# A change to a kernel

A Trainium2 kernel in raw Bass. Each change is traced through the code before it is run; then its result is given, and at the end why.

## The inputs

From the reference program:

~~~python
D_MODEL = 1024
BATCH = 1
SEQ = 512
DEPTH = 1
MIX_WIDTH = D_MODEL
N_BRANCH = 3
CONV_A_K = 3
CONF_K = 31
CHUNK = 128
SGU_HEADS = 8
SGU_HEAD_DIM = MIX_WIDTH // SGU_HEADS
D_FF = 4 * D_MODEL
EPS = 1e-6
IN_COLS = 3 * MIX_WIDTH + 2 * MIX_WIDTH + 2 * MIX_WIDTH + N_BRANCH * D_MODEL
SPLITS = tuple(int(s) for s in np.cumsum([MIX_WIDTH] * 7 + [D_MODEL] * 2))
kernel_name = "hybrid_conv_sgu_gated_block"
_drawn_inputs = setup_inputs
def setup_inputs(seed: int = 0) -> dict:
    key = jax.random.key(seed)
    ks = jax.random.split(key, 24)
    n = jax.random.normal
    f32 = jnp.float32
    def gain(k, shape):
        return 1.0 + 0.05 * n(k, shape, f32)
    return {
        "x": n(ks[0], (BATCH, SEQ, D_MODEL), f32),
        "norm_mix_pre": gain(ks[1], (DEPTH, D_MODEL)),
        "norm_mix_post": gain(ks[2], (DEPTH, D_MODEL)),
        "norm_ffn_pre": gain(ks[3], (DEPTH, D_MODEL)),
        "norm_ffn_post": gain(ks[4], (DEPTH, D_MODEL)),
        "w_in": n(ks[5], (DEPTH, D_MODEL, IN_COLS), f32) * D_MODEL ** -0.5,
        "conv_a_w": n(ks[6], (DEPTH, CONV_A_K, MIX_WIDTH), f32) * CONV_A_K ** -0.5,
        "conf_dw_w": n(ks[7], (DEPTH, CONF_K, MIX_WIDTH), f32) * CONF_K ** -0.5,
        "conf_dw_b": 0.02 * n(ks[8], (DEPTH, MIX_WIDTH), f32),
        "conf_ln_g": gain(ks[9], (DEPTH, MIX_WIDTH)),
        "conf_ln_b": 0.02 * n(ks[10], (DEPTH, MIX_WIDTH), f32),
        "sgu_ln_g": gain(ks[11], (DEPTH, MIX_WIDTH)),
        "sgu_ln_b": 0.02 * n(ks[12], (DEPTH, MIX_WIDTH), f32),
        "sgu_ws": n(ks[13], (DEPTH, SGU_HEADS, CHUNK, CHUNK), f32) * CHUNK ** -0.5,
        "sgu_b": 1.0 + 0.1 * n(ks[14], (DEPTH, SGU_HEADS, CHUNK), f32),
        "w_branch": n(ks[15], (DEPTH, N_BRANCH, MIX_WIDTH, D_MODEL), f32) * MIX_WIDTH ** -0.5,
        "w_out": n(ks[16], (DEPTH, D_MODEL, D_MODEL), f32) * D_MODEL ** -0.5,
        "w_ff1": n(ks[17], (DEPTH, D_MODEL, D_FF), f32) * D_MODEL ** -0.5,
        "w_ff2": n(ks[18], (DEPTH, D_FF, D_MODEL), f32) * D_FF ** -0.5,
    }
def setup_inputs(seed=0):
    import zlib
    import numpy as np
    out = dict(_drawn_inputs(seed))
    spreads = {}
    factors = {'conf_dw_b': 4.471,
     'conf_ln_g': 2.931,
     'conf_ln_b': 8.0,
     'sgu_ln_g': 4.687,
     'sgu_ln_b': 8.0}
    for name, (base, spread) in spreads.items():
        noise = np.random.default_rng([zlib.crc32(name.encode()), seed]).standard_normal(out[name].shape)
        drawn = base * np.exp(spread * noise) if base else spread * noise
        out[name] = __import__('jax').numpy.asarray(drawn.astype(out[name].dtype))
    for name, factor in factors.items():
        out[name] = (out[name] * factor).astype(out[name].dtype)
    return out
~~~

## The kernel

This version passes the check below. Parts that the changes do not touch are left out, as marked.

~~~python
from contextlib import ExitStack
import concourse.bass as bass
from concourse import mybir
F32 = mybir.dt.float32
F32R = mybir.dt.float32r
ALU = mybir.AluOpType
ACT = mybir.ActivationFunctionType
P = 128
D = 1024
SEQ = 512
KT = D // P
CH = SEQ // P
HALF = D // 2
CONV_A = 3
CONF_K = 31
PAD = CONF_K - 1
QUARTERS = 4
EPS = 1e-6
ROOT_D = 32
assert ROOT_D ** 2 == D
RING = 4
RAW = 2
EARLY = 3
COL_A = 0
COL_CONF = COL_A + CONV_A
COL_CONF_B = COL_CONF + CONF_K
COL_LN_G = COL_CONF_B + 1
COL_LN_B = COL_LN_G + 1
COL_SGU_G = COL_LN_B + 1
COL_SGU_B = COL_SGU_G + 1
COLS = COL_SGU_B + 1
ROW_MIX_PRE, ROW_MIX_POST, ROW_FFN_PRE, ROW_FFN_POST = range(4)
U_V = 0
U_MIX = U_V + 2 * CH
PER_TILE = 6
U_GATE = U_MIX + PER_TILE * KT
U_OUT = U_GATE + 3 * 2 * KT
U_FF = U_OUT + KT
PER_QUARTER = 2 * KT
UNITS = U_FF + QUARTERS * PER_QUARTER
TAPS_OWN = (4, 4, 3, 4)
TAPS_NEXT = (3, 3)
N_OWN, N_NEXT = sum(TAPS_OWN), sum(TAPS_NEXT)
N_LATE = CONF_K - 1 - N_OWN - N_NEXT
BLOCKS = ((0, 0), (1, 0), (2, 0), (0, 1), (1, 1), (2, 1), (3, 0), (3, 1))
BLOCK_PIECES = ([(n, piece) for n in range(2) for piece in range(CH - 1)] +
                [(n, CH - 1) for n in range(2)] +
                [(n, piece) for n in range(2, len(BLOCKS)) for piece in range(CH)])
class Count:
    def __init__(self, first, i=None, per=0):
        self.first, self.i, self.per = first, i, per
    def plus(self, n):
        return Count(self.first + n, self.i, self.per)
    def times(self, n, more=0):
        here = n * self.first + more
        return here if self.i is None else self.i * (n * self.per) + here
    @property
    def ring(self):
        return self.first % RING
    @property
    def raw(self):
        return self.first % RAW
    def loads(self):
        here = 16 * (self.first // RAW + 1)
        return here if self.i is None else self.i * (16 * self.per // RAW) + here
def build(nc, x_d, units_d, cols_d, rows_d, ws_d, bs_d, out_d):
    with ExitStack() as ctx:
        def sb(name, shape, dt=F32):
            return ctx.enter_context(nc.sbuf_tensor(name, shape, dt))
        def sem(name):
            return ctx.enter_context(nc.semaphore(name))
        raw = sb("raw", [P, RAW, D])
        w_hi = sb("w_hi", [P, RING, D], F32R)
        w_lo = sb("w_lo", [P, RING, D], F32R)
        a_hi = sb("a_hi", [P, KT, SEQ], F32R)
        a_lo = sb("a_lo", [P, KT, SEQ], F32R)
        b_hi = sb("b_hi", [P, KT, SEQ], F32R)
        b_lo = sb("b_lo", [P, KT, SEQ], F32R)
        c_hi = sb("c_hi", [P, KT, SEQ], F32R)
        c_lo = sb("c_lo", [P, KT, SEQ], F32R)
        wide = sb("wide", [P, CH * D])
        by_token = wide[:, :].rearrange("p (c n) -> p c n", c=CH)
# ... lines 83 to 85 left out
        row = [glu_flat[:, n * D:(n + 1) * D] for n in range(3)]
# ... lines 87 to 91 left out
        v_hi = sb("v_hi", [P, CH, P], F32R)
        v_lo = sb("v_lo", [P, CH, P], F32R)
        ws_raw = sb("ws_raw", [P, 2, P])
        ws_hi = sb("ws_hi", [P, P], F32R)
        ws_lo = sb("ws_lo", [P, P], F32R)
        bs_row = sb("bs_row", [P, 2, P])
        duo = sb("duo", [P, 2, SEQ])
        th, h_copy = duo[:, 0, :], duo[:, 1, :]
        prod = sb("prod", [P, CONV_A - 1 + SEQ])
        y_a = sb("y_a", [P, SEQ])
        u_act = sb("u_act", [P, SEQ])
        y_s = sb("y_s", [P, SEQ])
# ... lines 104 to 113 left out
        rstd = sb("rstd", [P, 4 * CH])
        power = sb("power", [P, CH])
        ps = ctx.enter_context(nc.psum_tensor("ps", [P, 8, 512], F32))
        raw_loaded = [sem(f"raw_loaded{n}") for n in range(RAW)]
        x_loaded = [sem(f"x_loaded{n}") for n in range(CH)]
        x_again = sem("x_again")
        rows_loaded = sem("rows_loaded")
# ... lines 121 to 123 left out
        w_hi_ready = sem("w_hi_ready")
        w_lo_ready = sem("w_lo_ready")
        unit_done = sem("unit_done")
# ... lines 127 to 147 left out
        a_step = sem("a_step")
# ... lines 149 to 155 left out
        spatial_done = sem("spatial_done")
        u_ready = sem("u_ready")
        s_step = sem("s_step")
# ... lines 159 to 179 left out
        mixed_in = sem("mixed_in")
        wide_cleared = sem("wide_cleared")
        hidden_relu = sem("hidden_relu")
        hidden_hi = sem("hidden_hi")
        hidden_sq = sem("hidden_sq")
        hidden_lo = sem("hidden_lo")
        mlp_sum = sem("mlp_sum")
        out_weighted = sem("out_weighted")
        out_ready = sem("out_ready")
        out_stored = sem("out_stored")
        def block_whole(engine, c, half, before, first_unit):
            if c < CH - 1:
                engine.wait_ge(block_done, before + BLOCKS.index((c, half)) + 1)
            else:
                engine.wait_ge(unit_done, first_unit + CH * (half + 1))
        block = ctx.enter_context(nc.Block())
        @block.sync
        def _(sp):
            def load(unit, slot):
                sp.dma_start(raw[:, slot, :], units_d[unit]).then_inc(raw_loaded[slot], 16)
            for c in range(CH):
                sp.dma_start(resid[:, c, :], x_d[c * P:(c + 1) * P, :]).then_inc(x_loaded[c], 16)
                if c < RAW:
                    load(c, c)
            sp.dma_start(cols[:, :, :], cols_d).then_inc(cols_loaded, 16)
            with sp.Fori(1, UNITS // RAW) as i:
                for slot in range(RAW):
                    sp.wait_ge(w_lo_ready, i * RAW + (slot - RAW + 1))
                    load(i * RAW + slot, slot)
            for c in range(CH):
                for half in range(2):
                    sp.wait_ge(out_ready, 2 * c + half + 1)
                    w = slice(half * HALF, (half + 1) * HALF)
                    sp.dma_start(out_d[c * P:(c + 1) * P, w], by_token[:, c, w]).then_inc(out_stored, 16)
            sp.wait_ge(out_stored, 16 * 2 * CH)
        @block.gpsimd
        def _(pool):
# ... lines 217 to 225 left out
            def inverse_rms(n, column, halves=False):
                nonlocal steps
                pool.wait_ge(sumsq_ready, column + 1 + halves)
                other = sumsq[:, column + 1:column + 2] if halves else 0.0
                nc.gpsimd.tensor_scalar(meansq[:, n:n + 1], sumsq[:, column:column + 1], other, EPS,
                                        ALU.add, ALU.add).then_inc(meansq_step, 1)
                steps += 1
                pool.wait_ge(meansq_step, steps)
                nc.gpsimd.tensor_tensor(rstd[:, n:n + 1], meansq[:, n:n + 1], power[:, 0:1],
                                        ALU.pow).then_inc(rstd_ready, 1)
            for c in range(CH):
                inverse_rms(c, c)
            def load_spatial(j, slot):
                pool.dma_start(ws_raw[:, slot, :], ws_d[j]).then_inc(spatial_loaded[slot], 16)
                pool.dma_start(bs_row[:, slot, :],
                               bs_d[j:j + 1, :].to_broadcast([P, P])).then_inc(spatial_loaded[slot], 16)
            def mask_spatial(slot, loads):
                pool.wait_ge(spatial_loaded[slot], loads)
                nc.gpsimd.affine_select(out=ws_raw[:, slot, :], in_=ws_raw[:, slot, :],
                                        compare_op=ALU.is_ge, fill=0.0, base=0, pattern=[[1, P]],
                                        channel_multiplier=-1).then_inc(ws_masked, 1)
# ... lines 247 to 268 left out
            for j in range(1, KT):
                pool.wait_ge(squared, j + 1)
                if j > 1:
                    pool.wait_ge(sq_sum, j - 1)
                nc.gpsimd.tensor_tensor(nrm[:, 0, :], nrm[:, 0, :], nrm[:, j, :],
                                        ALU.add).then_inc(sq_sum, 1)
            for c in range(CH):
                inverse_rms(CH + 2 * c, CH + 3 * c, halves=True)
                inverse_rms(CH + 2 * c + 1, CH + 3 * c + 2)
            pool.wait_ge(turned, 4 * CH)
            nc.gpsimd.memset(wide[:, :], 0.0).then_inc(wide_cleared, 1)
            for c in range(CH):
                inverse_rms(3 * CH + c, 4 * CH + 2 * c, halves=True)
        @block.scalar
        def _(act):
            def copy_hi(dst, src, scale=1.0):
                return nc.scalar.activation(dst, src, ACT.Copy, scale=scale)
            def split_hi(u, into=None, free=True):
                act.wait_ge(raw_loaded[u.raw], u.loads())
                if free and u.first >= RING:
                    act.wait_ge(unit_done, u.times(1, 1 - RING))
                copy_hi(w_hi[:, u.ring, :] if into is None else into,
                        raw[:, u.raw, :]).then_inc(w_hi_ready, 1)
            def after(u):
                act.wait_ge(unit_done, u.times(1, 1))
            def sum_squares(n, src, dump):
                nc.scalar.activation(dump, src, ACT.Square, scale=1 / ROOT_D,
                                     accum_out=sumsq[:, n:n + 1]).then_inc(sumsq_ready, 1)
            def turned_hi(n, c, dst, banks):
                for g in range(2):
                    act.wait_ge(turned, 2 * n + g + 1)
                    copy_hi(dst[:, 4 * g:4 * g + 4, c * P:(c + 1) * P],
                            ps[:, banks + g, :].rearrange("p (k t) -> p k t", k=4)
                            ).then_inc(act_hi_ready, 1)
# ... lines 303 to 374 left out
            def gate(u, n, b):
                after(u)
                if n.first >= 2:
                    act.wait_ge(gated, n.times(1, -1))
                nc.scalar.activation(duo[:, b, :], ps[:, 2 * b, :], ACT.Tanh,
                                     scale=0.5).then_inc(gate_ready, 1)
                split_hi(u.plus(RING))
            def behind_branch(u):
                after(u.plus(1))
                split_hi(u.plus(1 + RING))
# ... lines 385 to 418 left out
            with act.Fori(0, KT // 2) as i:
                for b in range(2):
# ... lines 421 to 424 left out
                    act.wait_ge(merged_ready, j.times(1, KT + 1))
                    copy_hi(c_hi[:, j.times(1), :], merged[:, j.times(1), :], 0.5).then_inc(merged_hi, 1)
                    split_hi(u.plus(1 + RING))
            for n in range(CH):
                split_hi(Count(U_OUT + CH + n), resident(a_hi, n), free=False)
            def first_ff(units):
                for n in units:
                    act.wait_ge(unit_done, U_OUT + n + 1)
                    split_hi(Count(U_FF + n), free=False)
            for c in range(CH):
                if c == CH - 1:
                    turned_hi(CH + c - 1, c - 1, b_hi, 2 * (c - 1))
# ... lines 437 to 442 left out
                if c == CH - 1:
                    first_ff((2, 3))
                act.wait_ge(mixed_in, 4 * c + 3)
                sum_squares(CH + 3 * c + 2, resid[:, c, :].rearrange("p (b n) -> p b n", b=2),
                            ps[:, 2 * c:2 * c + 2, :])
                if c == CH - 2:
                    first_ff((0, 1))
            turned_hi(2 * CH - 1, CH - 1, b_hi, 2 * (CH - 1))
            def hidden_unit(u, n):
                after(u)
                if n.first % KT >= 2:
                    act.wait_ge(hidden_lo, n.times(1, -1))
                h = duo[:, n.first % 2, :]
                nc.scalar.activation(h, ps[:, n.first % KT, :], ACT.Relu).then_inc(hidden_relu, 1)
                act.wait_ge(hidden_relu, n.times(1, 1))
                nc.scalar.activation(a_hi[:, n.first % KT, :], h, ACT.Square).then_inc(hidden_hi, 1)
                split_hi(u.plus(RING))
            with act.Fori(0, QUARTERS - 1) as q:
                for n in range(KT):
                    hidden_unit(Count(U_FF + n, q, PER_QUARTER), Count(n, q, KT))
                for n in range(KT):
                    u = Count(U_FF + KT + n, q, PER_QUARTER)
                    after(u)
                    split_hi(u.plus(RING))
            for n in range(KT):
                hidden_unit(Count(U_FF + (QUARTERS - 1) * PER_QUARTER + n), Count((QUARTERS - 1) * KT + n))
            for n in range(CH):
                split_hi(Count(UNITS - CH + n), resident(c_hi, n), free=False)
            for c in range(CH):
                for half in range(2):
                    act.wait_ge(mlp_sum, ((QUARTERS - 1) * CH + c) * 2 + half + 1)
                    sum_squares(4 * CH + 2 * c + half, by_token[:, c, half * HALF:(half + 1) * HALF],
                                ps[:, 2 * c + half, :])
        @block.vector
        def _(dve):
            def lo(dst, src, hi, scale=None):
                if scale is None:
                    return nc.vector.tensor_tensor(dst, src, hi, ALU.subtract)
                return nc.vector.scalar_tensor_tensor(out=dst, in0=src, scalar=scale, in1=hi,
                                                      op0=ALU.mult, op1=ALU.subtract)
            def split_lo(u, into=None, hi=None):
                dve.wait_ge(w_hi_ready, u.times(1, 1))
                lo(w_lo[:, u.ring, :] if into is None else into, raw[:, u.raw, :],
                   w_hi[:, u.ring, :] if hi is None else hi).then_inc(w_lo_ready, 1)
            def after(u):
                dve.wait_ge(unit_done, u.times(1, 1))
            def turned_lo(n, c, hi, dst, banks):
                for g in range(2):
                    dve.wait_ge(act_hi_ready, 2 * n + g + 1)
                    lo(dst[:, 4 * g:4 * g + 4, c * P:(c + 1) * P],
                       ps[:, banks + g, :].rearrange("p (k t) -> p k t", k=4),
                       hi[:, 4 * g:4 * g + 4, c * P:(c + 1) * P]).then_inc(act_lo_ready, 1)
            dve.wait_ge(rows_loaded, 16)
            for c in range(CH):
# ... lines 497 to 510 left out
            def statistics(half):
                for c in range(CH):
                    dve.wait_ge(v_ready, half * CH + c + 1)
                    nc.vector.bn_stats(bn[:, c, half, :],
                                       by_token[:, c, half * HALF:(half + 1) * HALF]).then_inc(bn_ready, 1)
# ... lines 516 to 532 left out
            def conf_taps(tile, first, many, before):
                for n in range(many):
                    k = first + n
                    if not (isinstance(before(n), int) and before(n) == 0):
                        dve.wait_ge(conf_tap, before(n))
                    nc.vector.scalar_tensor_tensor(
                        out=conf[:, tile, :], in0=glu[:, tile, k:k + SEQ],
                        scalar=cols[:, tile, COL_CONF + k:COL_CONF + k + 1], in1=conf[:, tile, :],
                        op0=ALU.mult, op1=ALU.add).then_inc(conf_tap, 1)
# ... lines 542 to 545 left out
                def taps_own(step):
                    nonlocal own
                    done = own
                    own += TAPS_OWN[step]
                    conf_taps(tile, 1 + done, TAPS_OWN[step],
                              lambda n: j.times(N_OWN + N_NEXT, done + n))
                def taps_next(step):
                    nonlocal late
                    if first:
                        return
                    done = late
                    late += TAPS_NEXT[step]
                    conf_taps(j.times(1, -1), 1 + N_OWN + done, TAPS_NEXT[step],
                              lambda n: j.times(N_OWN + N_NEXT, done + n - N_NEXT))
# ... lines 560 to 696 left out
            for c in range(CH):
# ... lines 698 to 706 left out
                nc.vector.scalar_tensor_tensor(out=resid[:, c, :], in0=by_token[:, c, :],
                                               scalar=rstd[:, CH + 2 * c:CH + 2 * c + 1],
                                               in1=resid[:, c, :], op0=ALU.mult,
                                               op1=ALU.add).then_inc(mixed_in, 1)
                dve.wait_ge(mixed_in, 4 * c + 3)
                nc.vector.tensor_tensor(by_token[:, c, :], resid[:, c, :], row[1],
                                        ALU.mult).then_inc(mixed_in, 1)
                if 0 < c < CH - 1:
                    turned_lo(CH + c - 1, c - 1, b_hi, b_lo, 2 * (c - 1))
                if c == CH - 1:
                    split_lo(Count(U_FF + 2))
                dve.wait_ge(rstd_ready, CH + 2 * c + 2)
                dve.wait_ge(mixed_in, 4 * c + 4)
                nc.vector.tensor_scalar(by_token[:, c, :], by_token[:, c, :],
                                        rstd[:, CH + 2 * c + 1:CH + 2 * c + 2], None,
                                        ALU.mult).then_inc(normed, 1)
                for n in {CH - 2: (0, 1), CH - 1: (3,)}.get(c, ()):
                    split_lo(Count(U_FF + n))
            turned_lo(2 * CH - 1, CH - 1, b_hi, b_lo, 2 * (CH - 1))
            def hidden_unit(u, n):
                place = n.first % KT
                h = duo[:, n.first % 2, :]
                after(u)
                split_lo(u.plus(RING))
                dve.wait_ge(hidden_hi, n.times(1, 1))
                nc.vector.tensor_tensor(h, h, h, ALU.mult).then_inc(hidden_sq, 1)
                dve.wait_ge(hidden_sq, n.times(1, 1))
                lo(a_lo[:, place, :], h, a_hi[:, place, :]).then_inc(hidden_lo, 1)
            dve.wait_ge(wide_cleared, 1)
            with dve.Fori(0, QUARTERS - 1) as q:
                for n in range(KT):
                    hidden_unit(Count(U_FF + n, q, PER_QUARTER), Count(n, q, KT))
                for n in range(KT):
                    u = Count(U_FF + KT + n, q, PER_QUARTER)
                    after(u)
                    if n % CH == CH - 1:
                        half = n // CH
                        for c in range(CH):
                            y = by_token[:, c, half * HALF:(half + 1) * HALF]
                            nc.vector.tensor_tensor(y, y, ps[:, half * CH + c, :],
                                                    ALU.add).then_inc(mlp_sum, 1)
                    split_lo(u.plus(RING))
            for n in range(KT):
                hidden_unit(Count(U_FF + (QUARTERS - 1) * PER_QUARTER + n), Count((QUARTERS - 1) * KT + n))
            for n in range(CH):
                split_lo(Count(UNITS - CH + n), resident(c_lo, n), resident(c_hi, n))
            sums = (QUARTERS - 1) * 2 * CH
            dve.wait_ge(mlp_sum, sums)
            for c in range(CH):
                for half in range(2):
                    w = slice(half * HALF, (half + 1) * HALF)
                    block_whole(dve, c, half, len(BLOCKS) - 2, UNITS - KT)
                    nc.vector.tensor_tensor(by_token[:, c, w], by_token[:, c, w],
                                            ps[:, 2 * c + half, :], ALU.add).then_inc(mlp_sum, 1)
                    if c:
                        dve.wait_ge(out_ready, 2 * c)
                    dve.wait_ge(mlp_sum, sums + 2 * c + half + 1)
                    nc.vector.tensor_tensor(weighted[:, w], by_token[:, c, w], row[2][:, w],
                                            ALU.mult).then_inc(out_weighted, 1)
# ... lines 766 to 774 left out
        def _(pe):
            def products(bank, left_hi, left_lo, right_hi, right_lo, first, final):
                nc.tensor.matmul(ps[:, bank, :], left_hi, right_hi, start=first, stop=False)
                nc.tensor.matmul(ps[:, bank, :], left_hi, right_lo, start=False, stop=False)
                return nc.tensor.matmul(ps[:, bank, :], left_lo, right_hi, start=False, stop=final)
            def ready(u):
                pe.wait_ge(w_lo_ready, u.times(1, 1))
            def channel_unit(u, hi, low, bank, before_tile=None):
                ready(u)
                for k in range(KT):
                    if before_tile:
                        before_tile(k)
                    w = slice(k * P, (k + 1) * P)
                    mm = products(bank, w_hi[:, u.ring, w], w_lo[:, u.ring, w], hi[:, k, :], low[:, k, :],
                                  k == 0, k == KT - 1)
                mm.then_inc(unit_done, 1)
            def token_block(c, piece, hi, low, right_hi, right_lo, bank):
                for n in range(2):
                    k = 2 * piece + n
                    t, w = slice(c * P, (c + 1) * P), slice(n * HALF, (n + 1) * HALF)
                    mm = products(bank, hi[:, k, t], low[:, k, t], right_hi[:, w], right_lo[:, w],
                                  k == 0, k == KT - 1)
                return mm
            def token_unit(u, piece, half, hi, low):
                ready(u)
                for c in range(CH):
                    mm = token_block(c, piece, hi, low, w_hi[:, u.ring, :], w_lo[:, u.ring, :],
                                     half * CH + c)
                mm.then_inc(unit_done, 1)
            def turn(n, c, banks):
                pe.wait_ge(normed, n + 1)
                for g in range(2):
                    for k in range(4):
                        at = (4 * g + k) * P
                        mm = nc.tensor.transpose(ps[:, banks + g, k * P:(k + 1) * P],
                                                 by_token[:, c, at:at + P], ident[:, :])
                    mm.then_inc(turned, 1)
            def resident_products(first_unit, hi, low, second_hi, second_lo, before_piece, between):
                for n, piece in BLOCK_PIECES:
                    c, half = BLOCKS[n]
                    u = Count(first_unit + half * CH + piece)
                    if c == 0:
                        ready(u)
                        if half == 0:
                            before_piece(piece)
                    w = ((w_hi[:, u.ring, :], w_lo[:, u.ring, :]) if half == 0 else
                         (resident(second_hi, piece), resident(second_lo, piece)))
                    mm = token_block(c, piece, hi, low, *w, 2 * c + half)
                    if c == CH - 1:
                        mm.then_inc(unit_done, 1)
                    elif piece == CH - 1:
                        mm.then_inc(block_done, 1)
                    between(n, piece)
            def s_v_block(c, n):
                u = Count(U_V + n)
                return token_block(c, n, a_hi, a_lo, w_hi[:, u.ring, :], w_lo[:, u.ring, :], c)
# ... lines 831 to 862 left out
            def pair(u, hi, low, b, whole=None):
                channel_unit(u, a_hi, a_lo, 2 * b)
                if whole is not None:
                    pe.wait_ge(whole, KT)
                channel_unit(u.plus(1), hi, low, 2 * b + 1)
# ... lines 868 to 887 left out
            def turn_between(n, piece):
                for c in range(CH - 1):
                    if (n, piece) == (BLOCKS.index((c, 1)) + 2, 1):
                        turn(CH + c, c, 2 * c)
            resident_products(U_OUT, c_hi, c_lo, a_hi, a_lo,
                              lambda piece: pe.wait_ge(merged_lo, 2 * piece + 2), turn_between)
            def early_unit(u, n, tokens):
                for k in range(KT):
                    w = slice(k * P, (k + 1) * P)
                    out = ps[:, n, tokens]
                    nc.tensor.matmul(out, w_hi[:, u.ring, w], b_hi[:, k, tokens], start=k == 0, stop=False)
                    nc.tensor.matmul(out, w_hi[:, u.ring, w], b_lo[:, k, tokens], start=False, stop=False)
                    mm = nc.tensor.matmul(out, w_lo[:, u.ring, w], b_hi[:, k, tokens], start=False,
                                          stop=k == KT - 1)
                return mm
            pe.wait_ge(act_lo_ready, 4 * CH - 2)
            for n in range(EARLY):
# ... lines 905 to 907 left out
                early_unit(Count(U_FF + n), n, slice(0, (CH - 1) * P))
            pe.wait_ge(act_lo_ready, 4 * CH)
            for n in range(EARLY):
                early_unit(Count(U_FF + n), n, slice((CH - 1) * P, SEQ)).then_inc(unit_done, 1)
            def up(u, n):
                channel_unit(u, b_hi, b_lo, n)
            with pe.Fori(0, QUARTERS - 1) as q:
                for n in range(EARLY, KT):
                    up(Count(U_FF + n, q, PER_QUARTER), n)
                for n in range(KT):
                    if n < CH:
                        pe.wait_ge(hidden_lo, Count(0, q, KT).times(1, 2 * n + 2))
                    token_unit(Count(U_FF + KT + n, q, PER_QUARTER), n % CH, n // CH, a_hi, a_lo)
                for n in range(EARLY):
                    up(Count(U_FF + PER_QUARTER + n, q, PER_QUARTER), n)
            for n in range(EARLY, KT):
                up(Count(U_FF + (QUARTERS - 1) * PER_QUARTER + n), n)
            before = (QUARTERS - 1) * KT
            resident_products(UNITS - KT, a_hi, a_lo, c_hi, c_lo,
                              lambda piece: pe.wait_ge(hidden_lo, before + 2 * piece + 2),
                              lambda n, piece: None)
SILU_TILES = {5: (0,), 6: (1, 2, 3), 7: (4, 5, 6, 7)}
def resident(buffer, n):
    return buffer[:, 2 * n:2 * n + 2, :].rearrange("p k t -> p (k t)")
def kernel(x, norm_mix_pre, norm_mix_post, norm_ffn_pre, norm_ffn_post, w_in, conv_a_w, conf_dw_w,
# ... lines 933 to 937 left out
    def channel_units(w):
        return w.reshape(KT, P, -1, P).transpose(2, 1, 0, 3).reshape(-1, P, D)
    def token_units(w):
        return w.reshape(CH, 2, P, 2, HALF).transpose(3, 0, 2, 1, 4).reshape(-1, P, D)
    a_h, a_b, a_c, c_a, c_g, s_u, s_v, g_a, g_c, g_s = np.split(np.asarray(w_in)[0], 10, axis=1)
    w_branch, w_out = np.asarray(w_branch)[0], np.asarray(w_out)[0]
    w_ff1, w_ff2 = np.asarray(w_ff1)[0], np.asarray(w_ff2)[0]
    def interleave(*parts):
        return np.stack([channel_units(p) for p in parts], axis=1).reshape(-1, P, D)
    units = [token_units(s_v), interleave(c_g, c_a, a_h, a_c, a_b, s_u), interleave(g_a, w_branch[0]),
             interleave(g_s, w_branch[2]), interleave(g_c, w_branch[1]), token_units(w_out)]
    for q in range(QUARTERS):
        units += [channel_units(w_ff1[:, q * D:(q + 1) * D]), token_units(w_ff2[q * D:(q + 1) * D])]
    by_channel = np.concatenate([np.asarray(a)[0].reshape(-1, D) for a in
                                 (conv_a_w, conf_dw_w, conf_dw_b, conf_ln_g, conf_ln_b, sgu_ln_g, sgu_ln_b)])
    arrays = {
# ... lines 954 to 963 left out
    ins = [nc.dram_tensor(name, a.shape, F32, kind="ExternalInput").ap() for name, a in arrays.items()]
    out = nc.dram_tensor("y_out", (SEQ, D), F32, kind="ExternalOutput").ap()
# ... lines 966 to 969 left out
~~~

## The check

Each version is built for the chip and then run in the instruction-level simulator with its race detector on. The run must end, and the outputs must be finite and agree with the reference within bounds. A version can fail by a data race, a semaphore race, a deadlock, NaN or inf, wrong values, a read of memory that it has not written, or a refusal by the build. The simulator fills memory that was never written with NaN and refuses most reads of bytes that still belong to an earlier tile.

## Change 1, to the kernel above

~~~diff
--- before.py
+++ after.py
@@ -36,8 +36,55 @@
 U_GATE = U_MIX + PER_TILE * KT
 U_OUT = U_GATE + 3 * 2 * KT
 U_FF = U_OUT + KT
-PER_QUARTER = 2 * KT
-UNITS = U_FF + QUARTERS * PER_QUARTER
+STRASSEN = QUARTERS - 1
+PRODUCTS = {
+    3: (0, (0, 1), (1, 1), 2, ((0, 1, 1), (1, 1, 1))),
+    6: (2, (0, 0), (0, 1), 4, ((1, 1, 1),)),
+    4: (1, (1, 0), (0, 0), 6, ((0, 0, 1), (1, 0, 1))),
+    2: (5, (0, 0), None, 0, ((1, 0, -1), (1, 1, 1))),
+    1: (6, (1, 1), (0, 0), 2, ((0, 0, 1), (1, 1, 1))),
+    5: (4, (1, 1), None, 4, ((0, 0, -1), (0, 1, 1))),
+    7: (3, (1, 0), (1, 1), 6, ((0, 0, -1),)),
+}
+PIECES = ((3, 0), (6, 0), (3, 1), (6, 1), (4, 0), (2, 0), (4, 1), (2, 1),
+          (1, 0), (5, 0), (1, 1), (5, 1), (7, 0), (7, 1))
+PER_QUARTER = KT + len(PIECES)
+U_LAST = U_FF + STRASSEN * PER_QUARTER
+UNITS = U_LAST + 2 * KT
+HIDDEN_ORDER = (0, 4, 1, 5, 2, 6, 3, 7)
+SETS = len(PRODUCTS)
+NEGATED_AFTER = {0: 8, 2: 10}
+def ff_unit(q, k):
+    return U_FF + q * PER_QUARTER + k
+def piece_unit(q, n):
+    return ff_unit(q, KT + n)
+def sums_before(q, n):
+    return 2 * sum(len(PRODUCTS[p][4]) for p, h in PIECES * q + PIECES[:n] if h == 1)
+def piece_done(product):
+    return PIECES.index((product, 1)) + 1
+SLOTS = 8
+FF_SLOT = {U_FF + n: n % SLOTS for n in range(U_LAST - U_FF)}
+FF_SLOT |= {U_LAST + n: (2, 3, 6, 7, 0, 1)[n % 6] for n in range(2 * KT)}
+def earlier_in_slot(u):
+    return [v for v in range(U_FF, u) if FF_SLOT[v] == FF_SLOT[u]]
+def ff_loads(u):
+    before = U_FF // RAW if FF_SLOT[u] < RAW else 0
+    return 16 * (before + len(earlier_in_slot(u)) + 1)
+def piece_of(u):
+    if u >= U_LAST or (u - U_FF) % PER_QUARTER < KT:
+        return None
+    return PIECES[(u - U_FF) % PER_QUARTER - KT]
+def has_second(u):
+    return piece_of(u) is not None and PRODUCTS[piece_of(u)[0]][2] is not None
+def seconds(u):
+    return 16 * (sum(has_second(v) for v in earlier_in_slot(u)) + 1)
+def source(u, second=False):
+    q, k = divmod(u - U_FF, PER_QUARTER) if u < U_LAST else (STRASSEN, u - U_LAST)
+    if piece_of(u) is None:
+        return U_FF + 2 * KT * q + k
+    product, h = piece_of(u)
+    k_half, n_half = PRODUCTS[product][2 if second else 1]
+    return U_FF + 2 * KT * q + KT + CH * n_half + 2 * k_half + h
 TAPS_OWN = (4, 4, 3, 4)
 TAPS_NEXT = (3, 3)
 N_OWN, N_NEXT = sum(TAPS_OWN), sum(TAPS_NEXT)
@@ -65,17 +112,21 @@
         return here if self.i is None else self.i * (16 * self.per // RAW) + here
 def build(nc, x_d, units_d, cols_d, rows_d, ws_d, bs_d, out_d):
     with ExitStack() as ctx:
+        place = {}
         def sb(name, shape, dt=F32):
+            place[name] = -(-nc.sbuf_base // 32) * 32
             return ctx.enter_context(nc.sbuf_tensor(name, shape, dt))
+        def over(name, shape, first, skip=0, dt=F32):
+            return nc.alloc_sbuf_tensor_at(name, shape, dt, offset=place[first] + 4 * skip)
         def sem(name):
             return ctx.enter_context(nc.semaphore(name))
         raw = sb("raw", [P, RAW, D])
         w_hi = sb("w_hi", [P, RING, D], F32R)
         w_lo = sb("w_lo", [P, RING, D], F32R)
+        b_hi = sb("b_hi", [P, KT, SEQ], F32R)
+        b_lo = sb("b_lo", [P, KT, SEQ], F32R)
         a_hi = sb("a_hi", [P, KT, SEQ], F32R)
         a_lo = sb("a_lo", [P, KT, SEQ], F32R)
-        b_hi = sb("b_hi", [P, KT, SEQ], F32R)
-        b_lo = sb("b_lo", [P, KT, SEQ], F32R)
         c_hi = sb("c_hi", [P, KT, SEQ], F32R)
         c_lo = sb("c_lo", [P, KT, SEQ], F32R)
         wide = sb("wide", [P, CH * D])
@@ -95,9 +146,9 @@
         ws_hi = sb("ws_hi", [P, P], F32R)
         ws_lo = sb("ws_lo", [P, P], F32R)
         bs_row = sb("bs_row", [P, 2, P])
+        prod = sb("prod", [P, CONV_A - 1 + SEQ])
         duo = sb("duo", [P, 2, SEQ])
         th, h_copy = duo[:, 0, :], duo[:, 1, :]
-        prod = sb("prod", [P, CONV_A - 1 + SEQ])
         y_a = sb("y_a", [P, SEQ])
         u_act = sb("u_act", [P, SEQ])
         y_s = sb("y_s", [P, SEQ])
@@ -114,7 +165,17 @@
         rstd = sb("rstd", [P, 4 * CH])
         power = sb("power", [P, CH])
         ps = ctx.enter_context(nc.psum_tensor("ps", [P, 8, 512], F32))
-        raw_loaded = [sem(f"raw_loaded{n}") for n in range(RAW)]
+        set_hi = over("set_hi", [P, SETS, CH, SEQ // 2], "a_hi", dt=F32R)
+        set_lo = over("set_lo", [P, SETS, CH, SEQ // 2], "a_hi", SETS * 2 * SEQ, dt=F32R)
+        raw_c = over("raw_c", [P, 2, D], "a_hi", SETS * 4 * SEQ)
+        raw_v = over("raw_v", [P, 2, D], "v_hi")
+        combo = over("combo", [P, SETS - 2, SEQ // 2], "y_a")
+        pair = duo[:, :, :].rearrange("p j (h t) -> p (j h) t", h=2)
+        slots = [raw[:, 0, :], raw[:, 1, :], raw_v[:, 0, :], raw_v[:, 1, :],
+                 raw_c[:, 0, :], raw_c[:, 1, :], row[0], row[1]]
+        raw_loaded = [sem(f"raw_loaded{n}") for n in range(SLOTS)]
+        raw_added = [sem(f"raw_added{n}") for n in range(SLOTS)]
+        raw_negated = sem("raw_negated")
         x_loaded = [sem(f"x_loaded{n}") for n in range(CH)]
         x_again = sem("x_again")
         rows_loaded = sem("rows_loaded")
@@ -183,6 +244,10 @@
         hidden_hi = sem("hidden_hi")
         hidden_sq = sem("hidden_sq")
         hidden_lo = sem("hidden_lo")
+        pair_squared = sem("pair_squared")
+        combo_ready = sem("combo_ready")
+        set_hi_ready = sem("set_hi_ready")
+        set_lo_ready = sem("set_lo_ready")
         mlp_sum = sem("mlp_sum")
         out_weighted = sem("out_weighted")
         out_ready = sem("out_ready")
@@ -202,10 +267,25 @@
                 if c < RAW:
                     load(c, c)
             sp.dma_start(cols[:, :, :], cols_d).then_inc(cols_loaded, 16)
-            with sp.Fori(1, UNITS // RAW) as i:
+            with sp.Fori(1, U_FF // RAW) as i:
                 for slot in range(RAW):
                     sp.wait_ge(w_lo_ready, i * RAW + (slot - RAW + 1))
                     load(i * RAW + slot, slot)
+            for u in range(U_FF, UNITS):
+                slot = FF_SLOT[u]
+                if earlier_in_slot(u):
+                    sp.wait_ge(w_lo_ready, earlier_in_slot(u)[-1] + 1)
+                elif slot < 2:
+                    sp.wait_ge(w_lo_ready, u - RAW + 1)
+                elif slot < 4:
+                    sp.wait_ge(spatial_done, KT)
+                    sp.wait_ge(a_step, 3 * KT)
+                    sp.wait_ge(s_step, 3 * KT)
+                elif slot < 6:
+                    sp.wait_ge(unit_done, U_FF)
+                else:
+                    sp.wait_ge(mixed_in, 4 * CH)
+                sp.dma_start(slots[slot], units_d[source(u)]).then_inc(raw_loaded[slot], 16)
             for c in range(CH):
                 for half in range(2):
                     sp.wait_ge(out_ready, 2 * c + half + 1)
@@ -277,6 +357,20 @@
                 inverse_rms(CH + 2 * c + 1, CH + 3 * c + 2)
             pool.wait_ge(turned, 4 * CH)
             nc.gpsimd.memset(wide[:, :], 0.0).then_inc(wide_cleared, 1)
+            negated = 0
+            for q in range(STRASSEN):
+                for n, (product, h) in enumerate(PIECES):
+                    u = piece_unit(q, n)
+                    if not has_second(u):
+                        continue
+                    slot = FF_SLOT[u]
+                    if product == 1:
+                        negated += 1
+                        pool.wait_ge(raw_negated, negated)
+                    else:
+                        pool.wait_ge(raw_loaded[slot], ff_loads(u))
+                    pool.dma_start(slots[slot], units_d[source(u, second=True)],
+                                   accum_op=ALU.add).then_inc(raw_added[slot], 16)
             for c in range(CH):
                 inverse_rms(3 * CH + c, 4 * CH + 2 * c, halves=True)
         @block.scalar
@@ -289,6 +383,15 @@
                     act.wait_ge(unit_done, u.times(1, 1 - RING))
                 copy_hi(w_hi[:, u.ring, :] if into is None else into,
                         raw[:, u.raw, :]).then_inc(w_hi_ready, 1)
+            def ff_hi(u, into=None, free=True):
+                slot = FF_SLOT[u]
+                if has_second(u):
+                    act.wait_ge(raw_added[slot], seconds(u))
+                else:
+                    act.wait_ge(raw_loaded[slot], ff_loads(u))
+                if free:
+                    act.wait_ge(unit_done, u + 1 - RING)
+                copy_hi(w_hi[:, u % RING, :] if into is None else into, slots[slot]).then_inc(w_hi_ready, 1)
             def after(u):
                 act.wait_ge(unit_done, u.times(1, 1))
             def sum_squares(n, src, dump):
@@ -430,7 +533,7 @@
             def first_ff(units):
                 for n in units:
                     act.wait_ge(unit_done, U_OUT + n + 1)
-                    split_hi(Count(U_FF + n), free=False)
+                    ff_hi(U_FF + n, free=False)
             for c in range(CH):
                 if c == CH - 1:
                     turned_hi(CH + c - 1, c - 1, b_hi, 2 * (c - 1))
@@ -448,29 +551,46 @@
                 if c == CH - 2:
                     first_ff((0, 1))
             turned_hi(2 * CH - 1, CH - 1, b_hi, 2 * (CH - 1))
-            def hidden_unit(u, n):
-                after(u)
-                if n.first % KT >= 2:
-                    act.wait_ge(hidden_lo, n.times(1, -1))
-                h = duo[:, n.first % 2, :]
-                nc.scalar.activation(h, ps[:, n.first % KT, :], ACT.Relu).then_inc(hidden_relu, 1)
-                act.wait_ge(hidden_relu, n.times(1, 1))
-                nc.scalar.activation(a_hi[:, n.first % KT, :], h, ACT.Square).then_inc(hidden_hi, 1)
-                split_hi(u.plus(RING))
-            with act.Fori(0, QUARTERS - 1) as q:
-                for n in range(KT):
-                    hidden_unit(Count(U_FF + n, q, PER_QUARTER), Count(n, q, KT))
-                for n in range(KT):
-                    u = Count(U_FF + KT + n, q, PER_QUARTER)
-                    after(u)
-                    split_hi(u.plus(RING))
+            def hidden_pair(q, p):
+                n = q * CH + p
+                for e in range(2):
+                    u = ff_unit(q, 2 * p + e)
+                    act.wait_ge(unit_done, u + 1)
+                    if n:
+                        act.wait_ge(set_lo_ready, 2 * n - 1)
+                    nc.scalar.activation(duo[:, e, :], ps[:, 2 * p + e, :], ACT.Relu).then_inc(hidden_relu, 1)
+                    ff_hi(u + RING)
+                act.wait_ge(hidden_relu, 2 * n + 2)
+                nc.scalar.activation(duo[:, :, :], duo[:, :, :], ACT.Square).then_inc(pair_squared, 1)
+                act.wait_ge(pair_squared, n + 1)
+                copy_hi(set_hi[:, 0:2, p, :], pair[:, 0:4:3, :]).then_inc(set_hi_ready, 1)
+                act.wait_ge(combo_ready, 3 * n + 3)
+                copy_hi(set_hi[:, 2:SETS, p, :], combo[:, :, :]).then_inc(set_hi_ready, 1)
+            for q in range(STRASSEN):
+                for p in range(CH):
+                    hidden_pair(q, p)
+                for n in range(len(PIECES)):
+                    act.wait_ge(unit_done, piece_unit(q, n) + 1)
+                    ff_hi(piece_unit(q, n) + RING)
+                    if n in NEGATED_AFTER:
+                        u = piece_unit(q, NEGATED_AFTER[n])
+                        act.wait_ge(raw_loaded[FF_SLOT[u]], ff_loads(u))
+                        copy_hi(slots[FF_SLOT[u]], slots[FF_SLOT[u]], -1.0).then_inc(raw_negated, 1)
+            act.wait_ge(set_lo_ready, 2 * STRASSEN * CH)
             for n in range(KT):
-                hidden_unit(Count(U_FF + (QUARTERS - 1) * PER_QUARTER + n), Count((QUARTERS - 1) * KT + n))
+                act.wait_ge(unit_done, U_LAST + n + 1)
+                if n >= 2:
+                    act.wait_ge(hidden_lo, n - 1)
+                h = duo[:, n % 2, :]
+                nc.scalar.activation(h, ps[:, n, :], ACT.Relu).then_inc(hidden_relu, 1)
+                act.wait_ge(hidden_relu, STRASSEN * KT + n + 1)
+                nc.scalar.activation(a_hi[:, n, :], h, ACT.Square).then_inc(hidden_hi, 1)
+                ff_hi(U_LAST + n + RING)
             for n in range(CH):
-                split_hi(Count(UNITS - CH + n), resident(c_hi, n), free=False)
+                ff_hi(UNITS - CH + n, resident(c_hi, n), free=False)
             for c in range(CH):
                 for half in range(2):
-                    act.wait_ge(mlp_sum, ((QUARTERS - 1) * CH + c) * 2 + half + 1)
+                    act.wait_ge(mlp_sum, sums_before(STRASSEN, 0) + 2 * c + half + 1)
                     sum_squares(4 * CH + 2 * c + half, by_token[:, c, half * HALF:(half + 1) * HALF],
                                 ps[:, 2 * c + half, :])
         @block.vector
@@ -484,6 +604,10 @@
                 dve.wait_ge(w_hi_ready, u.times(1, 1))
                 lo(w_lo[:, u.ring, :] if into is None else into, raw[:, u.raw, :],
                    w_hi[:, u.ring, :] if hi is None else hi).then_inc(w_lo_ready, 1)
+            def ff_lo(u, into=None, hi=None):
+                dve.wait_ge(w_hi_ready, u + 1)
+                lo(w_lo[:, u % RING, :] if into is None else into, slots[FF_SLOT[u]],
+                   w_hi[:, u % RING, :] if hi is None else hi).then_inc(w_lo_ready, 1)
             def after(u):
                 dve.wait_ge(unit_done, u.times(1, 1))
             def turned_lo(n, c, hi, dst, banks):
@@ -714,43 +838,62 @@
                 if 0 < c < CH - 1:
                     turned_lo(CH + c - 1, c - 1, b_hi, b_lo, 2 * (c - 1))
                 if c == CH - 1:
-                    split_lo(Count(U_FF + 2))
+                    ff_lo(U_FF + 2)
                 dve.wait_ge(rstd_ready, CH + 2 * c + 2)
                 dve.wait_ge(mixed_in, 4 * c + 4)
                 nc.vector.tensor_scalar(by_token[:, c, :], by_token[:, c, :],
                                         rstd[:, CH + 2 * c + 1:CH + 2 * c + 2], None,
                                         ALU.mult).then_inc(normed, 1)
                 for n in {CH - 2: (0, 1), CH - 1: (3,)}.get(c, ()):
-                    split_lo(Count(U_FF + n))
+                    ff_lo(U_FF + n)
             turned_lo(2 * CH - 1, CH - 1, b_hi, b_lo, 2 * (CH - 1))
-            def hidden_unit(u, n):
-                place = n.first % KT
-                h = duo[:, n.first % 2, :]
-                after(u)
-                split_lo(u.plus(RING))
-                dve.wait_ge(hidden_hi, n.times(1, 1))
+            def hidden_pair(q, p):
+                n = q * CH + p
+                for e in range(2):
+                    u = ff_unit(q, 2 * p + e)
+                    dve.wait_ge(unit_done, u + 1)
+                    ff_lo(u + RING)
+                dve.wait_ge(pair_squared, n + 1)
+                if n:
+                    dve.wait_ge(set_lo_ready, 2 * n)
+                nc.vector.tensor_tensor(combo[:, 0:2, :], pair[:, 1:4:2, :], pair[:, 0:4:2, :],
+                                        ALU.subtract).then_inc(combo_ready, 1)
+                nc.vector.tensor_tensor(combo[:, 2:4, :], pair[:, 2:4, :], pair[:, 0:2, :],
+                                        ALU.subtract).then_inc(combo_ready, 1)
+                nc.vector.tensor_tensor(combo[:, 4, :], pair[:, 0, :], pair[:, 3, :],
+                                        ALU.subtract).then_inc(combo_ready, 1)
+                dve.wait_ge(set_hi_ready, 2 * n + 1)
+                lo(set_lo[:, 0:2, p, :], pair[:, 0:4:3, :], set_hi[:, 0:2, p, :]).then_inc(set_lo_ready, 1)
+                dve.wait_ge(set_hi_ready, 2 * n + 2)
+                lo(set_lo[:, 2:SETS, p, :], combo[:, :, :], set_hi[:, 2:SETS, p, :]).then_inc(set_lo_ready, 1)
+            dve.wait_ge(wide_cleared, 1)
+            for q in range(STRASSEN):
+                for p in range(CH):
+                    hidden_pair(q, p)
+                for n, (product, h) in enumerate(PIECES):
+                    dve.wait_ge(unit_done, piece_unit(q, n) + 1)
+                    ff_lo(piece_unit(q, n) + RING)
+                    if h == 0:
+                        continue
+                    bank, into = PRODUCTS[product][3:]
+                    if sums_before(q, n):
+                        dve.wait_ge(mlp_sum, sums_before(q, n))
+                    for t in range(2):
+                        for m_half, n_half, sign in into:
+                            y = by_token[:, 2 * m_half + t, n_half * HALF:(n_half + 1) * HALF]
+                            nc.vector.tensor_tensor(y, y, ps[:, bank + t, :],
+                                                    ALU.add if sign > 0 else ALU.subtract).then_inc(mlp_sum, 1)
+            for n in range(KT):
+                h = duo[:, n % 2, :]
+                dve.wait_ge(unit_done, U_LAST + n + 1)
+                ff_lo(U_LAST + n + RING)
+                dve.wait_ge(hidden_hi, n + 1)
                 nc.vector.tensor_tensor(h, h, h, ALU.mult).then_inc(hidden_sq, 1)
-                dve.wait_ge(hidden_sq, n.times(1, 1))
-                lo(a_lo[:, place, :], h, a_hi[:, place, :]).then_inc(hidden_lo, 1)
-            dve.wait_ge(wide_cleared, 1)
-            with dve.Fori(0, QUARTERS - 1) as q:
-                for n in range(KT):
-                    hidden_unit(Count(U_FF + n, q, PER_QUARTER), Count(n, q, KT))
-                for n in range(KT):
-                    u = Count(U_FF + KT + n, q, PER_QUARTER)
-                    after(u)
-                    if n % CH == CH - 1:
-                        half = n // CH
-                        for c in range(CH):
-                            y = by_token[:, c, half * HALF:(half + 1) * HALF]
-                            nc.vector.tensor_tensor(y, y, ps[:, half * CH + c, :],
-                                                    ALU.add).then_inc(mlp_sum, 1)
-                    split_lo(u.plus(RING))
-            for n in range(KT):
-                hidden_unit(Count(U_FF + (QUARTERS - 1) * PER_QUARTER + n), Count((QUARTERS - 1) * KT + n))
+                dve.wait_ge(hidden_sq, n + 1)
+                lo(a_lo[:, n, :], h, a_hi[:, n, :]).then_inc(hidden_lo, 1)
             for n in range(CH):
-                split_lo(Count(UNITS - CH + n), resident(c_lo, n), resident(c_hi, n))
-            sums = (QUARTERS - 1) * 2 * CH
+                ff_lo(UNITS - CH + n, resident(c_lo, n), resident(c_hi, n))
+            sums = sums_before(STRASSEN, 0)
             dve.wait_ge(mlp_sum, sums)
             for c in range(CH):
                 for half in range(2):
@@ -911,20 +1054,38 @@
                 early_unit(Count(U_FF + n), n, slice((CH - 1) * P, SEQ)).then_inc(unit_done, 1)
             def up(u, n):
                 channel_unit(u, b_hi, b_lo, n)
-            with pe.Fori(0, QUARTERS - 1) as q:
-                for n in range(EARLY, KT):
-                    up(Count(U_FF + n, q, PER_QUARTER), n)
-                for n in range(KT):
-                    if n < CH:
-                        pe.wait_ge(hidden_lo, Count(0, q, KT).times(1, 2 * n + 2))
-                    token_unit(Count(U_FF + KT + n, q, PER_QUARTER), n % CH, n // CH, a_hi, a_lo)
-                for n in range(EARLY):
-                    up(Count(U_FF + PER_QUARTER + n, q, PER_QUARTER), n)
-            for n in range(EARLY, KT):
-                up(Count(U_FF + (QUARTERS - 1) * PER_QUARTER + n), n)
-            before = (QUARTERS - 1) * KT
+            def bank_summed(q, n):
+                for product in {0: (2,), 2: (1,), 4: (5,), 6: (7,)}.get(n, ()):
+                    pe.wait_ge(mlp_sum, sums_before(q, piece_done(product)))
+            def piece(q, n):
+                product, h = PIECES[n]
+                which, _, _, bank, _ = PRODUCTS[product]
+                u = piece_unit(q, n)
+                ready(Count(u))
+                pe.wait_ge(set_lo_ready, 2 * (q * CH + 2 * h + 2))
+                if h == 0 and product in (3, 6, 4, 2):
+                    pe.wait_ge(hidden_relu, q * KT + bank + 2)
+                elif h == 0:
+                    pe.wait_ge(mlp_sum, sums_before(q, piece_done({1: 3, 5: 6, 7: 4}[product])))
+                for t in range(2):
+                    for k in range(2):
+                        at, w = slice(t * P, (t + 1) * P), slice(k * HALF, (k + 1) * HALF)
+                        mm = products(bank + t, set_hi[:, which, 2 * h + k, at], set_lo[:, which, 2 * h + k, at],
+                                      w_hi[:, u % RING, w], w_lo[:, u % RING, w],
+                                      (h, k) == (0, 0), (h, k) == (1, 1))
+                mm.then_inc(unit_done, 1)
+            for q in range(STRASSEN):
+                for n in range(EARLY if q == 0 else 0, KT):
+                    if q:
+                        bank_summed(q - 1, n)
+                    up(Count(ff_unit(q, n)), n)
+                for n in range(len(PIECES)):
+                    piece(q, n)
+            for n in range(KT):
+                bank_summed(STRASSEN - 1, n)
+                up(Count(U_LAST + n), n)
             resident_products(UNITS - KT, a_hi, a_lo, c_hi, c_lo,
-                              lambda piece: pe.wait_ge(hidden_lo, before + 2 * piece + 2),
+                              lambda piece: pe.wait_ge(hidden_lo, 2 * piece + 2),
                               lambda n, piece: None)
 SILU_TILES = {5: (0,), 6: (1, 2, 3), 7: (4, 5, 6, 7)}
 def resident(buffer, n):
@@ -947,7 +1108,8 @@
     units = [token_units(s_v), interleave(c_g, c_a, a_h, a_c, a_b, s_u), interleave(g_a, w_branch[0]),
              interleave(g_s, w_branch[2]), interleave(g_c, w_branch[1]), token_units(w_out)]
     for q in range(QUARTERS):
-        units += [channel_units(w_ff1[:, q * D:(q + 1) * D]), token_units(w_ff2[q * D:(q + 1) * D])]
+        up = channel_units(w_ff1[:, q * D:(q + 1) * D])
+        units += [up[list(HIDDEN_ORDER)] if q < STRASSEN else up, token_units(w_ff2[q * D:(q + 1) * D])]
     by_channel = np.concatenate([np.asarray(a)[0].reshape(-1, D) for a in
                                  (conv_a_w, conf_dw_w, conf_dw_b, conf_ln_g, conf_ln_b, sgu_ln_g, sgu_ln_b)])
     arrays = {
~~~

### Trace

1. Hunks in order.
- Constants: `PRODUCTS`, `PIECES` (14 pieces), `PER_QUARTER` 16→22, `U_LAST`, `UNITS`, `FF_SLOT`, and helpers for load counts and DRAM sources.
- Allocation: `b_hi`/`b_lo` move before `a_hi`; `prod` moves before `duo`; overlays `set_hi`, `set_lo`, `raw_c`, `raw_v`, `combo`; eight raw slots; semaphores `raw_added`, `raw_negated`, `pair_squared`, `combo_ready`, `set_hi_ready`, `set_lo_ready`.
- sync: feed-forward loads unrolled over eight slots.
- gpsimd: accumulating DMAs after the clear of `wide`.
- scalar: `ff_hi`, `hidden_pair`, negation, last quarter.
- vector: `ff_lo`, combinations, sums by product.
- PE: `bank_summed`, `piece`; banks 0–7 reused.
- host: `HIDDEN_ORDER` for the first three quarters.

2. Numbers. U_MIX=8, U_GATE=56, U_OUT=104, U_FF=112, U_LAST=112+66=178, UNITS=194. DRAM still holds 112+64=176 units. Could index 193 be read? No: `source(u)` uses `U_FF + 2 * KT * q + k`, at most 112+48+15=175.

3. Is the algebra right? `HIDDEN_ORDER` puts tiles p and p+4 in the two rows of `duo`. `pair` indices 0..3 are then A00, A10, A01, A11 (token half, hidden half). `pair[:, 0:4:3, :]` gives sets 0=A00, 1=A11. Combos give 2=A10−A00, 3=A11−A01, 4=A01−A00, 5=A11−A10, 6=A00−A11. Products:
 P3=A00(B01+B11); P6=(A10−A00)(B00+B01); P4=A11(B10+B00); P2=(A11−A10)B00; P1=(A00−A11)(B00−B11), since B11 is negated first; P5=(A01−A00)B11; P7=(A11−A01)(B10+B11).
 C01=P3+P5=A00B01+A01B11. C10=P4−P2=A11B10+A10B00. C00=P4+P1−P5−P7: the terms A11B00, A00B11, A11B10, A11B11, A01B11 cancel, leaving A00B00+A01B10. C11=P3+P6+P2+P1 leaves A10B01+A11B11. The signs in `PRODUCTS` match each.

4. Do weight rows match the set columns? `source` adds `CH * n_half + 2 * k_half + h`; host piece c holds hidden tiles 2c, 2c+1. For k_half 1, h=1 that is piece 3, tiles 6 and 7; the PE reads `set_hi[:, which, 2 * h + k, at]`, p=2,3, whose second members are tiles 6 and 7. Consistent.

5. Overlay extents, in floats. a_hi, a_lo, c_hi, c_lo are adjacent: 16384. `set_hi` is 7·4·256=7168, `set_lo` runs 7168–14336, `raw_c` 14336–16384. Exact. `raw_v` needs 2048: v_hi 512 + v_lo 512 + ws_raw 256 + ws_hi 128 + ws_lo 128 + bs_row 256 = 1792, then 256 of the moved `prod`'s 514. `combo` needs 1280 of y_a+u_act+y_s=1536. No overrun into `duo`. All sizes before `prod` are multiples of 32 bytes, so no gap appears.

6. Are old owners finished? `raw_c` covers the end of c_lo; sync waits `unit_done, U_FF`, and the last blocks of `resident_products` are (3,0),(3,1), which carry those increments. Set writes start after `unit_done` 113. The Trainium skill states that matmuls complete in program order, so resident w_out reads of a_hi/a_lo are over. Slots 6 and 7 wait for `mixed_in` 16, reached by the `row[1]` multiply of c=3. Slots 2 and 3 wait for `spatial_done` 8, `a_step` 24, `s_step` 24; the increments of these lie in left-out lines, so their totals cannot be confirmed.

7. Raw slot counts. Slot 0: U_FF waits `w_lo_ready` 111 and expects 16·57=912, matching 56 earlier loads. First reuse is u=120 (piece 0), which waits `w_lo_ready` 113. Slots 2–7 start at 16. At U_LAST, slots follow (2,3,6,7,0,1); `earlier_in_slot` is generic, so counts hold. Omitting 4 and 5 matters: c_lo is then rewritten by `resident(c_lo, n)` while no DMA targets `raw_c`.

8. Accumulating DMA. Could it race with the first load? Pool waits `raw_loaded[slot]`, or `raw_negated` for product 1. Scalar then waits `raw_added[slot]`, vector waits `w_hi_ready`, and the next load waits `w_lo_ready`. Chained. The Trainium skill requires GpSimd issue for accumulation and an earlier completion wait; both are met. `NEGATED_AFTER` 0→8 and 2→10 are (1,0),(1,1), in the order pool counts them.

9. Does negation deadlock? After piece 0, scalar waits for piece 8's load; sync needs `w_lo_ready` of piece 0, already given since the PE used it. Pieces 1–7 before it in sync's order need only ups 1–7. After piece 2, piece 10 needs piece 2's lo part, also given. Pool reaches piece 8 before scalar needs it at `ff_hi(piece 4 + 4)`. No cycle.

10. `hidden_pair`, n=0. Relu 1,2; `hidden_relu` 2; square; `pair_squared` 1; combos 1–3; `set_hi_ready` 1 and 2; `set_lo_ready` 1 and 2. n=1: relu overwrites `duo` after `set_lo_ready` 1. Could combo reads still run? Scalar waited `combo_ready` 3 earlier in its stream, so they ended. Combo rewrite waits `set_lo_ready` 2, which itself followed `set_hi_ready` 2, so the scalar read ended too. Last n=11 gives 24, the count scalar waits for before the final quarter.

11. Can set writes of quarter q+1 meet PE reads of q? Scalar and vector wait `unit_done` of `ff_unit(q+1, 0)`, after all 14 pieces in PE order. The piece wait `2 * (q * CH + 2 * h + 2)` is 4 then 8 for q=0: pairs 0–1, then 0–3.

12. PSUM. Pieces 3, 6, 4, 2 use banks 2, 4, 6, 0 after `hidden_relu` `q*8+bank+2`, covering both banks. Products 1, 5, 7 retake 2, 4, 6 after the sums of 3, 6, 4. Sums per quarter: 2·(2+1+2+2+2+2+1)=24. Next ups wait for products 2, 1, 5, 7 before banks 0, 2, 4, 6, and banks 1, 3, 5, 7 follow. The groups of different products open at once between h=0 and h=1 occupy distinct banks, so `first_mm` does not clear another group. Vector reads only finished banks.

13. Progress at a quarter's end. Up 0 needs product 2's sums at piece index 7; up 6 needs product 7 at 13. Vector's `ff_lo` at piece 13 serves up 3, whose scalar part follows the same unit. No wait points backward.

14. Last quarter. `hidden_hi`, `hidden_sq`, `hidden_lo` now count from zero, and every wait on them dropped its offset. `hidden_relu` starts at 24, matching `STRASSEN * KT + n + 1`. Rings: `ff_hi(U_LAST + n + RING)` reaches U_LAST+11, then the four resident pieces. The final `mlp_sum` base is 72 in both scalar and vector. a_hi writes follow `unit_done` U_LAST+1, after all set reads by the PE.

15. Operands and names. `pair` inside the PE function is local to it, so the `duo` view is untouched elsewhere. Vector sums have one PSUM input. Set buffers are F32R outputs of scalar copies and vector subtractions. Gpsimd touches no PSUM. Overlays add no SBUF.

16. Weighing: no fault found. The riskiest access is the accumulating DMA into negated slots, closed by `pool.wait_ge(raw_negated, negated)` and `act.wait_ge(raw_added[slot], seconds(u))`. Residual doubt lies in the unseen totals of `a_step` and `s_step` and the overlay's address computation. The forecast is a pass.

Verdict before the run: it passes the check (chance of passing: 82 in 100).

### Result

The version passed the check. It also gave the right result on a Trainium2 chip.

## Why change 1 passed

A near version failed with a data race:

~~~text
RaceCondition: Single-core race (core 0)
WRITE(raw_c_51) without proper synchronization with prior op READ(b_lo) which is PE instruction #2872, but this WRITE is only synchronized with PE instructions through #2858. The current op is SDMA packets on HWDGE queue of SP (qSPDynamicHW) engines 0,1,2,3,4,5,6,7,8,9,10,11,12,13,14,15 (#121 on engine 0).
Prior Instruction I-5753 :  PE Matmult out=[dt.float32@ps_set:[[4096, 128], [1, 384]]] in=[dt.float32r@b_lo_set+2048:[[4096, 128], [1, 384]], dt.float32r@w_hi_set+512:[[4096, 128], [1, 128]]] start_tensor_calc=False stop_tensor_calc=False tile_size=(128, 128) tile_position=(0, 0) 
[cut]
~~~

From that version to this one:

~~~diff
--- before.py
+++ after.py
@@ -124,8 +124,8 @@
         w_hi = sb("w_hi", [P, RING, D], F32R)
         w_lo = sb("w_lo", [P, RING, D], F32R)
+        b_hi = sb("b_hi", [P, KT, SEQ], F32R)
+        b_lo = sb("b_lo", [P, KT, SEQ], F32R)
         a_hi = sb("a_hi", [P, KT, SEQ], F32R)
         a_lo = sb("a_lo", [P, KT, SEQ], F32R)
-        b_hi = sb("b_hi", [P, KT, SEQ], F32R)
-        b_lo = sb("b_lo", [P, KT, SEQ], F32R)
         c_hi = sb("c_hi", [P, KT, SEQ], F32R)
         c_lo = sb("c_lo", [P, KT, SEQ], F32R)
~~~

The easiest place to break was what lies under the overlay anchored at `a_hi`. `set_hi` and `set_lo` take 7168 floats each, and `raw_c` takes floats 14336 to 16384. The four 4096-float buffers from `a_hi` onward must therefore be dead when the overlay is written.

With `b_hi` and `b_lo` allocated before `a_hi`, those four are a_hi, a_lo, c_hi and c_lo. `raw_c` then covers the second half of c_lo. Its DMA follows `sp.wait_ge(unit_done, U_FF)`, the completion of the last unit of the first `resident_products` call, which reads c_lo; the second call reads it only after it is rewritten.

In the near version b_hi and b_lo came third and fourth, so `raw_c` began 14336 − 12288 = 2048 floats into b_lo. The message names that place: a PE read of `b_lo_set+2048` with 384 output columns, which is `early_unit` at k = 4. Those matmuls come after unit U_FF − 1, so the wait, likely the one behind "through #2858", cannot cover them. `b_lo` also stays live for every later `up`. In that layout the sets would overlap b_hi and the first half of b_lo too (not run).

The deciding rule, from the code and the message, is that a DMA into overlaid bytes must follow the last read of the old buffer.

The trace in hindsight. The forecast was right. Steps 5 and 6 decided it: the extents 7168, 14336 and 16384 recount correctly, and so does the `unit_done, U_FF` wait for c_lo.

The trace never said that b_hi and b_lo must outlive the overlay or why they moved, and step 16 ranked the accumulating DMA as riskiest instead. Step 6 left the totals of `a_step` and `s_step` to left-out lines, and step 16 doubted the overlay's address computation. The simulator run found no race there, and the chip's result was right.

To carry over. When new buffers are laid over old ones by an offset from one anchor, lay out the allocation order in numbers and check that every buffer under the span has had its last read before the overlay's first write.
